# A change to a kernel

A Trainium2 kernel in raw Bass. Each change is traced through the code before it is run; then its result is given, and at the end why.

## The inputs

From the reference program:

~~~python
D_MODEL = 1024
BATCH = 1
SEQ = 256
DEPTH = 2
N_MIXERS = 2
HEAD_DIM = 64
N_HEADS = D_MODEL // HEAD_DIM
ATTN_WIDTH = N_HEADS * HEAD_DIM
ROPE_THETA = 10000.0
NORM_EPS = 1e-6
NSA_KV_HEADS = 2
NSA_GROUP = N_HEADS // NSA_KV_HEADS
NSA_KV_WIDTH = NSA_KV_HEADS * HEAD_DIM
NSA_BRANCHES = 3
CMP_LEN = 32
CMP_STRIDE = 16
CMP_HIDDEN = 256
SLC_LEN = 64
SLC_TOP = 16
WIN_LEN = 512
NSA_IN = ATTN_WIDTH + 6 * NSA_KV_WIDTH + ATTN_WIDTH + NSA_BRANCHES * N_HEADS
SLC_Q_BLOCK = 32
WIN_Q_BLOCK = 128
DIL_PATTERNS = ((128, 1), (512, 4), (2048, 16))
DIL_GROUP_HEADS = (N_HEADS - 2 * (N_HEADS // 3), N_HEADS // 3, N_HEADS // 3)
DIL_IN = 4 * ATTN_WIDTH
DIL_Q_BLOCK = 32
CHUNK = 64
Q_BLOCK = 128
NEG_INF = -1e30
LN_EPS = 1e-5
RMS_EPS = 1e-6
MLA_HEADS = 8
MLA_Q_RANK = 384
MLA_KV_RANK = 256
MLA_NOPE = 64
MLA_ROPE = 32
MLA_V = 64
SWA_HEADS = 8
SWA_KV_HEADS = 2
SWA_WINDOW = 128
SWA_LEFT_CHUNKS = SWA_WINDOW // CHUNK
FOX_HEADS = 8
CK_HEADS = 8
CK_LEFT_CHUNKS = 8
def setup_inputs(seed=0):
    out = dict(first_inputs(seed))
    for name, value in second_inputs(seed + 1).items():
        if name != "x":
            out[name + "_2"] = value
    return out
def setup_inputs(seed=0):
    import zlib
    import numpy as np
    out = dict(_drawn_inputs(seed))
    spreads = {}
    factors = {'norm_g': 4.83,
     'ada_b': 4.11,
     'nsa_pe_k': 8.0,
     'nsa_pe_v': 8.0,
     'nsa_ck_w1': 3.87,
     'nsa_ck_w2': 3.81,
     'ab_q_norm_2': 8.0,
     'ab_kv_norm_2': 8.0,
     'ab_sinks_2': 8.0,
     'cd_rel_bias_2': 7.991}
    for name, (base, spread) in spreads.items():
        noise = np.random.default_rng([zlib.crc32(name.encode()), seed]).standard_normal(out[name].shape)
        drawn = base * np.exp(spread * noise) if base else spread * noise
        out[name] = jnp.asarray(drawn.astype(out[name].dtype))
    for name, factor in factors.items():
        out[name] = (out[name] * factor).astype(out[name].dtype)
    return out
~~~

## The kernel

This version passes the check below. Parts that the changes do not touch are left out, as marked.

~~~python
from contextlib import ExitStack
import numpy as np
import concourse.bass as bass
from concourse import mybir
P = 128
D = 1024
T = 256
NT = T // P
KT = D // P
H = 16
DH = 64
HALF = DH // 2
SLOTS = 2
SLOT = 3072
ADA_C, ADA_W = 8, 384
ADA_EARLY = 6
ADA_PE = 4
NSA_C, NSA_W = 8, 358
DIL_C, DIL_W = 16, 256
AB_C, AB_W = 4, 360
# ... lines 21 to 27 stand in the diff
EPS_RMS = 1e-6
EPS_LN = 1e-5
ALPHA = 4.0 ** 0.25
SCALE = DH ** -0.5
# ... lines 32 to 48 left out
class Tally:
    def __init__(self, eng, own):
        self.eng, self.own, self.n, self.turns = eng, own, {}, None
    def mark(self, ins, sem):
        ins.then_inc(sem, 1)
        self.n[sem.name] = self.n.get(sem.name, 0) + 1
    def done(self, ins, sem=None):
        sem = self.own if sem is None else sem
# ... lines 57 to 72 left out
    shape = list(a.shape)
    shape[axis] = n
    return a.broadcast_to(shape)
def two_stacks(nc, a, out):
    with ExitStack() as ctx:
        def sem(name):
            return ctx.enter_context(nc.semaphore(name))
# ... lines 80 to 83 left out
        def sb(name, shape, dt=F32, over=None, skip=0):
# ... lines 85 to 93 left out
        tok = sb("tok", [P, NT, D])
# ... lines 95 to 107 left out
        acc = sb("acc", [P, 2, ADA_W], over="probT")
# ... lines 109 to 114 left out
        mod0 = sb("mod0", [P, 3 * D])
# ... lines 116 to 143 left out
        G = [ctx.enter_context(nc.psum_tensor(f"G{i}", [P, 512], F32)) for i in range(4)]
        S = [ctx.enter_context(nc.psum_tensor(f"S{i}", [P, 512], F32)) for i in range(2)]
        TB = [ctx.enter_context(nc.psum_tensor(f"T{i}", [P, 512], F32)) for i in range(2)]
# ... lines 147 to 161 left out
        blkT = u[:, 1, 2864:2864 + 960].rearrange("p (v c g n) -> p v c g n", v=2, c=16, g=2)
# ... lines 163 to 166 left out
        landed = [sem(f"slot{i}_landed") for i in range(SLOTS)]
        hi_done, lo_done = sem("hi_done"), sem("lo_done")
        used = sem("used")
        x_loaded, tab_loaded, small_loaded = sem("x_loaded"), sem("tab_loaded"), sem("small_loaded")
        ident_loaded = sem("ident_loaded")
        c_loaded, c_ready, cb_ready = sem("c_loaded"), sem("c_ready"), sem("cb_ready")
        mod0_loaded, mod1_loaded, swa_loaded, ck_loaded = (sem(n) for n in ("mod0_loaded", "mod1_loaded", "swa_loaded", "ck_loaded"))
        vec_loaded, vec_used = [sem("vec0_loaded"), sem("vec1_loaded")], sem("vec_used")
        consts_set, stored = sem("consts_set"), sem("stored")
        mod1_used, swa_used = sem("mod1_used"), sem("swa_used")
        dve_step, act_step, pool_step = sem("dve_step"), sem("act_step"), sem("pool_step")
        early_landed = [sem(f"early{m}_landed") for m in range(ADA_EARLY)]
        early, late = stage("ada_early", "summed full taken"), stage("ada_late", "begun summed full taken")
        norm = stage("norm", "var rstd ready")
        turn = stage("turn", "turned taken low")
        out_ready = sem("out_ready")
        proj = {n: stage(n, "full taken") for n in ("nsa_in", "dil_in", "ab_in", "uq", "ukv", "cd_in")}
        outp = stage("outp", "full taken")
        ffn = [stage(f"ffn{i}", "gu_hi gu_lo dn_hi dn_lo gu_full silu_done hidden high act_ready") for i in range(2)]
        att = stage("att", "scores maxes probs turns turned pv outs")
        nsa_s = stage("nsa", "pos_turned pos_taken cmp_sub cmp_summed kc_ready blocks hidden hidden_act hid_turned hid_taken hid8 kv_full kcT_ready vbd scored cmp_exp cmp_prob cmp_turned cmp_taken cmp_out rot_ready keys_ready gates_exp silu")
        dil_s = stage("dil", "rot_ready lse_in lse_out silu")
        ab_s = stage("ab", "c_ready nope rot_ready")
        cd_s = stage("cd", "f_in f_exp f_ln f_ready cum aug_ready flipped bias_ready")
# ... lines 191 to 209 stand in the diff
            return ring[:, n % SLOTS, 0:cols]
        def tiles_of(n, k, w):
            return slot_of(n, k * w).rearrange("p (k w) -> p k w", k=k)
        def wait_landed(eng, n, more=0):
            eng.wait_ge(landed[n % SLOTS], more * 16 + 16 * (n // SLOTS + 1))
        def norm_ready(i):
            return 2 * (i + 1 if i < 3 else i - 1)
        block = ctx.enter_context(nc.Block())
        group_of = {}
        for name, n0 in first.items():
# ... lines 220 to 294 stand in the diff
            pe.wait_ge(late["summed"], c + 1)
            if c > 0:
                pe.wait_ge(late["taken"], c)
            pe.matmul(bank[:, 0:ADA_W], ones[:], late_parts(c), start=True, stop=True).then_inc(late["full"], 1)
# ... lines 299 to 301 left out
        def plan_turn(name, groups, split=False):
# ... lines 303 to 306 left out
        def turned_all(name):
            groups, _, t0, l0, split = turns[name]
            return (turn["low"], l0 + len(groups)) if split else (turn["taken"], t0 + sum(len(takes) for _, takes in groups))
        def turned_tile(name, t):
            _, _, _, l0, _ = turns[name]
# ... lines 312 to 314 left out
        def turn_src(g, take):
            rows, cols, dst, n = take
            return TB[g % 2][rows[0]:rows[1], cols[0]:cols[1]].rearrange("p (n c) -> p n c", n=n)[:, :, P - dst.shape[2]:]
        def turn_pe(pe, name, ready=None, tile=None):
            groups, _, t0, l0, split = turns[name]
            for g, (srcs, takes) in of_tile(groups, tile):
# ... lines 321 to 324 left out
                for n, (src, width) in enumerate(srcs):
                    ins = pe.transpose(TB[g % 2][0:width, n * P:(n + 1) * P], src, ident)
# ... lines 327 to 333 left out
        def turn_low(dve, name, tile=None):
            groups, _, t0, _, _ = turns[name]
            for g, (srcs, takes) in of_tile(groups, tile):
                dve.wait_ge(turn["taken"], t0 + g + 1)
                rows, cols, dst, n = takes[0]
                low = dst_low[name][g]
                dve.tensor_tensor(low, turn_src(g, takes[0]), dst.bitcast(F32), ALU.subtract).then_inc(turn["low"], 1)
        def rotate(tl, dst, src, c, s, n, half, t, scratch, ready=None):
# ... lines 342 to 352 left out
        def rows_to(dst, src, per=4, width=P, t_n=NT):
# ... lines 354 to 367 left out
        def att_pe(pe, name, between=None):
            jobs, b0 = att_jobs[name], att_base[name]
            n = len(jobs)
            for i in range(n + 3):
                if i < n:
                    q, k, _, _ = jobs[i]
                    if i >= 2:
                        pe.wait_ge(att["maxes"], 2 * (b0 + i - 1))
                    pe.matmul(S[i % 2][:, 0:P], q[:, 0:P], k[:, 0:P], start=True, stop=True)
                    pe.matmul(S[i % 2][:, P:SW], q[:, P:T], k[:, 0:T], start=True, stop=True).then_inc(att["scores"], 1)
                    if between is not None:
                        between(i)
                if 2 <= i < n + 2:
                    j = i - 2
                    pe.wait_ge(att["probs"], 2 * (b0 + j) + 2)
                    if j >= 2:
                        pe.wait_ge(att["turned"], b0 + j - 1)
                    for b in range(3):
                        ins = pe.transpose(TB[j % 2][:, b * P:(b + 1) * P], prob[:, j % 3, 1 + b * P:1 + (b + 1) * P], ident)
                    ins.then_inc(att["turns"], 1)
                if i >= 3:
                    j = i - 3
                    v = jobs[j][2]
                    pe.wait_ge(att["turned"], b0 + j + 1)
                    if j >= 3:
                        pe.wait_ge(att["outs"], b0 + j - 2)
                    o = G[j % 3]
                    pt = probT[:, j % 3, :]
                    pe.matmul(o[:, 0:P], pt[:, 0:P], v[0], start=True, stop=True)
                    pe.matmul(o[:, P:2 * P], pt[:, P:2 * P], v[0], start=True, stop=False)
                    pe.matmul(o[:, P:2 * P], pt[:, 2 * P:SW], v[1], start=False, stop=True).then_inc(att["pv"], 1)
        def att_dve(dve, tl, name, bias_of, scale_of, take, sink=None, between=None):
# ... lines 400 to 478 left out
        qaug = tok[:, :, 0:8 * FOXW]
        kaug = rotk[:, :, 0:8 * FOXW]
        cd_rot = (rows_to(qT, blocks_of(qaug, FOXW), width=FOXW) + rows_to(kT, blocks_of(kaug, FOXW), width=FOXW)
                  + rows_to(q2T, blocks_of(u[:, :, 1544:2056])) + rows_to(q2T[:, 4:8, :], blocks_of(u[:, :, 2056:2568])))
        for name, groups in (("h0", turn_full), ("nsa_kc", nsa_kc), ("nsa_plain", nsa_plain), ("nsa_rot", nsa_rot), ("o0", turn_full),
                             ("h1", turn_full), ("dil_rot", dil_rot), ("o1", turn_full), ("x0", turn_resid), ("ab_c", ab_c),
# ... lines 485 to 490 stand in the diff
            pool.memset(ones[:], 1.0).then_inc(consts_set, 1)
            pool.memset(kc2[:], 0.0).then_inc(consts_set, 1)
            pool.wait_ge(consts_set, 3)
            tl = Tally(pool, pool_step)
            def load_vec(v):
                if v >= 2:
                    pool.wait_ge(vec_used, v - 1)
                pool.dma_start(vec[:, v % 2, :], a["vecs"][v:v + 1, :].rearrange("a d -> (a d)").partition_broadcast(P)).then_inc(vec_loaded[v % 2], 16)
            def rstd_of(i):
                for t in range(NT):
                    pool.wait_ge(norm["var"], 2 * i + t + 1)
                    pool.tensor_tensor(rstd[:, t:t + 1], var[:, t:t + 1], mhalf[:, t:t + 1], ALU.pow).then_inc(norm["rstd"], 1)
            def rotate_all(dst, lo, scratch, ready):
                for t in range(NT):
                    rotate(tl, dst[:, t, :].rearrange("p (h d) -> p h d", h=H), u[:, t, lo:lo + D].rearrange("p (h d) -> p h d", h=H),
                           cos, sin, H, HALF, t, scratch, ready)
            load_vec(0)
            rstd_of(0)
            load_vec(1)
            load_vec(2)
            for dst, src in ((mod1[:], a["ada_b"][1:2, :]), (mod0[:, ADA_EARLY * ADA_W:], a["ada_b"][0:1, ADA_EARLY * ADA_W:])):
# ... lines 512 to 522 stand in the diff
                for k in range(LATE_DVE, KT):
                    tl.done(pool.tensor_tensor(late_term, w[:, k, :], csil[:, k:k + 1].broadcast_to([P, ADA_W]), ALU.mult))
                    tl.done(pool.tensor_tensor(part, part, late_term, ALU.add), late["summed"] if k == KT - 1 else None)
            rstd_of(1)
            for dst, lo in ((tok, 0), (rotk, D)):
                pool.wait_ge(proj["dil_in"]["taken"], 2 * ((lo + D) // DIL_W))
# ... lines 529 to 542 left out
            for lo, base in ((0, P), (P, 0), (2 * P, P)):
                pool.dma_start(b8[:, :, lo:lo + P], bass.AP(tensor=rev.tensor, offset=base, ap=[[1, P], [rev.shape[1], 8], [1, P]])).then_inc(ck_loaded, 16)
# ... lines 545 to 552 left out
        def _(pe):
# ... lines 554 to 557 left out
            def gemm_chunk(name, st, m, j, w, n_k=KT, before_tile=None):
# ... lines 559 to 561 left out
                for t in range(NT):
                    if before_tile is not None:
                        before_tile(t)
                    for k in range(n_k):
                        ins = split_products(G[(j % 2) * 2 + t][:, 0:w], hTh[:, k, t * P:(t + 1) * P], hTl[:, k, t * P:(t + 1) * P],
# ... lines 567 to 598 left out
            def ffn_pe(name, st):
                def gate_up(b, s):
                    pe.wait_ge(st["gu_lo"], s + 1)
                    for part in range(2):
                        bank = S[b][:, part * T:(part + 1) * T]
                        for k in range(KT):
# ... lines 605 to 607 left out
                            ins = pe.matmul(bank, wlo[b][:, at], hTh[:, k, :], start=False, stop=(k == KT - 1))
                    ins.then_inc(st["gu_full"], 1)
                def down(b, s, start, stop):
                    pe.wait_ge(st["dn_lo"], s + 1)
                    pe.wait_ge(st["act_ready"], s + 1)
                    for t in range(NT):
                        for half in range(2):
                            at = slice(2 * KT * P + half * 512, 2 * KT * P + (half + 1) * 512)
                            ts = slice(t * P, (t + 1) * P)
                            ins = split_products(G[2 * t + half][:], acth[:, b, ts], actl[:, b, ts], whi[b][:, at], wlo[b][:, at], start, stop)
# ... lines 618 to 621 left out
                with pe.Fori(0, (FF_STEPS - 2) // 2) as i:
                    for j in range(2):
                        s = i * 2 + (1 + j)
                        pe.wait_ge(st["hidden"], s)
# ... lines 626 to 628 left out
            def norm_tiles(i, per_tile=2):
                def ready(g):
                    if g % per_tile == 0:
                        pe.wait_ge(norm["ready"], norm_ready(i) - 1 + g // per_tile)
# ... lines 633 to 635 left out
            for m in range(ADA_EARLY):
                if m >= 2:
                    pe.wait_ge(early["taken"], m - 1)
                bank = S[m % 2][:, 0:ADA_W]
                pe.wait_ge(early_landed[m], 16)
# ... lines 641 to 643 left out
                pe.wait_ge(early["summed"], m + 1)
                pe.matmul(bank, ones[:], acc[:, m % 2, :], start=False, stop=True).then_inc(early["full"], 1)
            pe.wait_ge(ident_loaded, 16)
            st = proj["nsa_in"]
            for m in range(NSA_C):
# ... lines 649 to 656 stand in the diff
                        ins = pe.transpose(TB[0][:, v * 16:(v + 1) * 16], pe_rows[:, v, :], ident[0:16, 0:16])
                    ins.then_inc(nsa_s["pos_turned"], 1)
# ... lines 659 to 672 stand in the diff
            turn_pe(pe, "nsa_plain")
            pe.wait_ge(nsa_s["hidden_act"], 2)
            for v in range(2):
                for mh in range(2):
                    at = (2 * v + mh) * 2 * NCMP
                    ins = pe.transpose(G[3][:, at:at + 2 * NCMP], hidr[:, v, mh * P:(mh + 1) * P], ident[0:2 * NCMP, 0:2 * NCMP])
            ins.then_inc(nsa_s["hid_turned"], 1)
            pe.wait_ge(nsa_s["hid_taken"], 1)
            for mh in range(2):
                ins = pe.matmul(S[0][:, 0:2 * NCMP], w2[:, mh, 0:P], hid[:, 0, mh, :], start=(mh == 0), stop=(mh == 1))
            ins.then_inc(nsa_s["kv_full"], 1)
            pe.wait_ge(*turned_all("nsa_plain"))
            pe.wait_ge(nsa_s["kcT_ready"], 4)
            for t in range(NT):
                for pr in range(H // 2):
                    ins = pe.matmul(G[2 * t + pr // 4][:, (pr % 4) * P:(pr % 4 + 1) * P], q2T[:, pr, t * P:(t + 1) * P],
                                    kc2[:, pr // 4, :], start=True, stop=True)
            ins.then_inc(nsa_s["scored"], 1)
            pe.wait_ge(nsa_s["hid8"], 4)
            for g in range(2):
                for mh in range(2):
                    ins = pe.matmul(S[1][0:8 * NCMP, g * DH:(g + 1) * DH], hid8[:, g, mh, :], w2[:, mh, P:3 * DH],
                                    start=(mh == 0), stop=(mh == 1))
            ins.then_inc(nsa_s["kv_full"], 1)
# ... lines 697 to 699 left out
            pe.wait_ge(*turned_all("nsa_rot"))
            pe.wait_ge(nsa_s["cmp_prob"], 1)
            for b in range(4):
                ins = pe.transpose(TB[0][0:8 * NCMP, b * P:(b + 1) * P], sc[:, b * 8:(b + 1) * 8, :], ident)
            ins.then_inc(nsa_s["cmp_turned"], 1)
            pe.wait_ge(nsa_s["cmp_taken"], 1)
            pe.wait_ge(nsa_s["vbd"], 2)
# ... lines 707 to 721 stand in the diff
            pe.wait_ge(ab_s["c_ready"], 1)
            turn_pe(pe, "ab_c")
            pe.wait_ge(*turned_all("ab_c"))
            pe.wait_ge(proj["ab_in"]["taken"], 2 * AB_C)
            wide("uq", proj["uq"], 0, 3, 384)
            pe.wait_ge(proj["uq"]["taken"], 4)
            wide("ukv", proj["ukv"], 3, 2, 512)
            pe.wait_ge(ab_s["rot_ready"], 1)
            pe.wait_ge(ab_s["nope"], 4)
            pe.wait_ge(proj["ukv"]["taken"], 4)
            turn_pe(pe, "ab_rot")
            pe.wait_ge(*turned_all("ab_rot"))
# ... lines 734 to 736 left out
            pe.wait_ge(*turned_all("f0"))
            ffn_pe("ffn0", ffn[0])
            gemm("cd_in", proj["cd_in"], CD_C, CD_W, 0, "x1", norm_tiles(6))
            pe.wait_ge(proj["cd_in"]["taken"], 2 * CD_C)
            pe.wait_ge(ck_loaded, 48)
            for h in range(8):
                if h >= 4:
                    pe.wait_ge(cd_s["bias_ready"], h - 3)
                pe.matmul(G[h % 4][:, 0:SW], table("flip"), bias8[:, h * SW:(h + 1) * SW], start=True, stop=True).then_inc(cd_s["flipped"], 1)
# ... lines 746 to 749 left out
            pe.matmul(S[0][:, 8:16], ones[:], f[:, 0:8], start=False, stop=True).then_inc(cd_s["cum"], 1)
            pe.wait_ge(cd_s["aug_ready"], 1)
            pe.wait_ge(proj["cd_in"]["taken"], 2 * CD_C)
            turn_pe(pe, "cd_rot")
            pe.wait_ge(*turned_all("cd_rot"))
# ... lines 755 to 757 left out
            pe.wait_ge(*turned_all("f1"))
            ffn_pe("ffn1", ffn[1])
        @block.scalar
        def _(sc_e):
            tl = Tally(sc_e, act_step)
            sc_e.dma_start(csil, a["c"]).then_inc(c_loaded, 16)
# ... lines 764 to 776 stand in the diff
                sc_e.copy(whi[(k0 + j) % 2][:, 0:cols], raw).then_inc(hi_done, 1)
            def take_chunk(name, st, q, j, w):
                at = q * (2 * w) + j * w
                for t in range(NT):
                    if t == 0:
                        sc_e.wait_ge(st["full"], q * 2 + j + 1)
                    else:
                        sc_e.wait_ge(used, q * 2 + (split0[name] + j + 1))
                    dst = u[:, t, at:at + w] if isinstance(at, int) else u[:, t, bass.ds(at, w)]
                    sc_e.copy(dst, G[j * 2 + t][:, 0:w]).then_inc(st["taken"], 1)
# ... lines 787 to 820 left out
            def ffn_act(name, turn_name, st):
                n0, k0 = first[name], split0[name]
# ... lines 823 to 833 left out
                def silu(q, b):
                    sc_e.wait_ge(st["gu_full"], q * 2 + b + 1)
                    sc_e.activation(sil[:, b, :], S[b][:, 0:T], ACT.Silu).then_inc(st["silu_done"], 1)
                def high_act(q, b):
                    sc_e.wait_ge(st["hidden"], q * 2 + b + 1)
                    sc_e.copy(acth[:, b, :], act[:, b, :]).then_inc(st["high"], 1)
# ... lines 840 to 852 left out
                    silu(q, 0)
                    high_act(q, 0)
                    high_dn(q, 1)
# ... lines 856 to 862 stand in the diff
                sc_e.wait_ge(nsa_s["hidden"], 2 * v + 2)
                sc_e.activation(hidr[:, v, :], S[v][0:2 * NCMP, 0:256], ACT.Silu).then_inc(nsa_s["hidden_act"], 1)
            sc_e.wait_ge(early["full"], ADA_EARLY)
            nsa_high(0)
            sc_e.dma_start(tab[:, P:], a["tables"][:, P:]).then_inc(tab_loaded, 16)
            for dst, src in ((q_gain, a["q_norm"]), (kv_gain, a["kv_norm"]), (sinks, a["sinks"]), (forget, a["b_forget"])):
                sc_e.dma_start(dst, src.partition_broadcast(P)).then_inc(small_loaded, 16)
# ... lines 870 to 937 left out
            sc_e.activation(fox[:, 1, :], fox[:, 1, :], ACT.Ln, bias=1.0).then_inc(cd_s["f_ln"], 1)
# ... lines 939 to 944 left out
        def _(dve):
            tl = Tally(dve, dve_step)
            done = tl.done
            TT, STT, TS = dve.tensor_tensor, dve.scalar_tensor_tensor, dve.tensor_scalar
            def note(signal):
                done(dve.tensor_copy(scm[:, 0:1], mv[:, 0, 0:1]), signal)
            def ada_sum(raw, m):
                w = raw[:, 0:KT * ADA_W].rearrange("p (k w) -> p k w", k=KT)
                part = acc[:, m % 2, :]
                done(TS(part, w[:, ADA_PE, :], csil[:, ADA_PE:ADA_PE + 1], None, ALU.mult))
                for k in range(ADA_PE + 1, KT):
                    done(STT(part, w[:, k, :], csil[:, k:k + 1], part, ALU.mult, ALU.add), early["summed"] if k == KT - 1 else None)
            def ada_take(m):
# ... lines 958 to 965 stand in the diff
            def moments(src, t, pieces, layer_norm, eps):
                for c, piece in enumerate(src):
                    done(dve.bn_stats(bstat[:, t, c, :], piece))
                done(dve.bn_aggr(mv[:, t, :], bstat[:, t, 0:pieces, :]))
                v, mean = var[:, t:t + 1], mv[:, t, 0:1]
                if layer_norm:
                    done(TS(v, mv[:, t, 1:2], eps, None, ALU.add), norm["var"])
# ... lines 973 to 984 left out
            def ada_norm(i, mod, t):
                done(TT(tok[:, t, :], x[:, t, :], mod[:, D:2 * D], ALU.mult))
                dve.wait_ge(norm["rstd"], 2 * i + t + 1)
                done(STT(tok[:, t, :], tok[:, t, :], rstd[:, t:t + 1], mod[:, 0:D], ALU.mult, ALU.add), norm["ready"])
            def layer_norm(i, g, b, pieces, t):
                moments([], t, pieces, True, EPS_LN)
                done(STT(x[:, t, :], x[:, t, :], mv[:, t, 0:1], g, ALU.subtract, ALU.mult))
                dve.wait_ge(norm["rstd"], 2 * i + t + 1)
# ... lines 993 to 997 left out
            def project_out(i, name, gatev, between, finish, turn_name):
                turn_low(dve, f"o{i}")
                low(name, 0, 1, KT * OUT_W)
                for m in range(OUT_C):
                    for t in range(NT):
# ... lines 1003 to 1006 left out
                        cols = slice(m * OUT_W, (m + 1) * OUT_W)
                        y, part = G[(m % 2) * 2 + t][:, 0:OUT_W], x[:, t, cols]
# ... lines 1009 to 1026 left out
            def ffn_dve(i, name, turn_name):
# ... lines 1028 to 1031 left out
                def hidden(q, b):
# ... lines 1033 to 1045 left out
            def ffn_out(name, finish, turn_name=None):
                dve.wait_ge(used, split0[name] + FF_STEPS)
                for t in range(NT):
                    for half in range(2):
                        part = x[:, t, half * 512:(half + 1) * 512]
# ... lines 1051 to 1064 left out
            for m in range(ADA_EARLY):
                dve.wait_ge(early_landed[m], 16)
                ada_sum(early_raw[m], m)
                if m == 1:
                    dve.wait_ge(x_loaded, 16)
                    for t in range(NT):
                        moments([x[:, t, c * 512:(c + 1) * 512] for c in range(2)], t, 2, False, EPS_RMS)
                    dve.wait_ge(mod0_loaded, 16)
                if m >= 1:
                    ada_take(m - 1)
            ada_take(ADA_EARLY - 1)
            scale_gain(mod0)
# ... lines 1077 to 1115 stand in the diff
                kd = kdup[:, t, :].rearrange("p (n two d) -> p n two d", n=4, two=2)
                for lo, n in ((256, 0), (512, 2)):
                    rotate(tl, kd[:, n:n + 2, 0, :], u[:, t, lo:lo + P].rearrange("p (g d) -> p g d", g=2), cos, sin, 2, HALF, t, flat)
                done(dve.tensor_copy(kd[:, :, 1, :], kd[:, :, 0, :]), nsa_s["keys_ready"])
            nsa_low(5)
            dve.wait_ge(*turned_all("nsa_kc"))
            for v in range(2):
                for g in range(2):
                    for far in range(2):
                        src = a2[:, v, g, 16 * far:16 * far + 240].rearrange("p (n b two) -> p b n two", two=2, b=8)[:, :, :, 0]
                        done(TT(blkT[:, v, far * 8:far * 8 + 8, g, :], src, over(peT[:, v, far * 8:far * 8 + 8], 2, NCMP), ALU.add), nsa_s["blocks"])
            nsa_low(6)
# ... lines 1128 to 1135 stand in the diff
                    rows = slice(odd * DH, (odd + 1) * DH)
                    done(dve.tensor_copy(kc2[rows, g, odd * NCMP:(odd + 1) * NCMP], S[0][rows, g * NCMP:(g + 1) * NCMP]), nsa_s["kcT_ready"])
            dve.wait_ge(nsa_s["rot_ready"], NT)
            for g in range(2):
                for mh in range(2):
                    done(dve.tensor_copy(hid8[:, g, mh, :].rearrange("p (r n) -> p r n", r=8),
                                         over(hid[:, 1, mh, g * NCMP:(g + 1) * NCMP], 1, 8)), nsa_s["hid8"])
# ... lines 1143 to 1156 left out
            for t in range(NT):
                part = sc[:, t * H:(t + 1) * H, :]
# ... lines 1159 to 1167 left out
            dve.wait_ge(*turned_all("nsa_rot"))
# ... lines 1169 to 1173 left out
            def add_gated(j, o, r):
                h, branch = j % H, 1 + j // H
                done(TT(r, r, gates[:, :, h, branch], ALU.mult))
                for t in range(NT):
                    dst = tok[:, t, h * DH:(h + 1) * DH]
                    ins = STT(dst, o[:, t, :], r[:, t:t + 1], dst, ALU.mult, ALU.add)
# ... lines 1180 to 1193 stand in the diff
            gate_out(u[:, :, 1792:2816])
            low("nsa_out", 0, 0, KT * OUT_W)
            def norm_1(t):
                moments([], t, 4, False, EPS_RMS)
                ada_norm(1, mod1, t)
            project_out(0, "nsa_out", mod0[:, 2 * D:3 * D], lambda: low("dil_in", 0, 0, KT * DIL_W), norm_1, "h1")
            turn_low(dve, "h1", 1)
            low("dil_in", 0, 1, KT * DIL_W)
# ... lines 1202 to 1207 stand in the diff
            group = [g for g, n in enumerate(groups) for _ in range(n)]
            dve.wait_ge(*turned_all("dil_rot"))
            top, share = glse[:, 6, 0:NT], glse[:, 5, 0:6].rearrange("p (t g) -> p t g", t=NT)
# ... lines 1211 to 1246 left out
            for i, (lo, w, gain) in enumerate(latents):
                for t in range(NT):
                    moments([u[:, t, lo:lo + w]], t, 1, False, EPS_RMS)
                for t in range(NT):
                    dve.wait_ge(norm["rstd"], 2 * (3 + i) + t + 1)
                    ins = STT(tok[:, t, lo:lo + w], u[:, t, lo:lo + w], rstd[:, t:t + 1], gain, ALU.mult, ALU.mult)
# ... lines 1253 to 1378 left out
        "ada_w0": tiles(v["ada_w"][0], ADA_W), "ada_w1": tiles(v["ada_w"][1], ADA_W), "ada_b": v["ada_b"],
        "nsa_w_in": tiles(np.concatenate([v["nsa_w_in"][0][:, D:D + NSA_Q], v["nsa_w_in"][0][:, 0:D], v["nsa_w_in"][0][:, D + NSA_Q:]], axis=1), NSA_W),
# ... lines 1381 to 1384 left out
        "nsa_w_out": tiles(v["nsa_w_out"][0], OUT_W),
        "dil_w_in": tiles(v["dil_w_in"][0], DIL_W), "dil_w_out": tiles(v["dil_w_out"][0], OUT_W),
        "ab_w_in": tiles(v["ab_w_in_2"][0], AB_W), "ab_w_uq": tiles(v["ab_w_uq_2"][0], 768),
        "ab_w_ukv": tiles(v["ab_w_ukv_2"][0], 1024), "ab_w_out": tiles(v["ab_w_out_2"][0], OUT_W),
        "cd_w_in": tiles(v["cd_w_in_2"][0], CD_W), "cd_w_out": tiles(v["cd_w_out_2"][0], OUT_W),
        "ffn0": ffn_steps(v["ffn_w_gate_2"][0], v["ffn_w_up_2"][0], v["ffn_w_down_2"][0]),
        "ffn1": ffn_steps(v["ffn_w_gate_2"][1], v["ffn_w_up_2"][1], v["ffn_w_down_2"][1]),
# ... lines 1392 to 1404 left out
~~~

## The check

Each version is built for the chip and then run in the instruction-level simulator with its race detector on. The run must end, and the outputs must be finite and agree with the reference within bounds. A version can fail by a data race, a semaphore race, a deadlock, NaN or inf, wrong values, a read of memory that it has not written, or a refusal by the build. The simulator fills memory that was never written with NaN and refuses most reads of bytes that still belong to an earlier tile. The race detector takes semaphore waits and drains, with what follows from them, as order. Queue order serves between TensorE's matmuls and transposes, except in the row-tile case below; on another engine it does not order a compute instruction's write after an earlier compute instruction's read, whatever the distance. It also counts as data races, when nothing orders them, two engines on one PSUM bank and 32-partition quadrant, reads included; two matmuls from different row tiles of one tiling mode into one bank and quadrant; and two Pool instructions in which different Q7 cores both read or both write the same 16 partitions, the cores being counted from each operand's start partition. A wait on an engine's compute instruction covers its earlier compute instructions. Most reads of SBUF or PSUM bytes last written under another tensor's name are refused, padding included.

## Change 1, to the kernel above

~~~diff
--- before.py
+++ after.py
@@ -21,7 +21,7 @@
 CD_C, CD_W = 10, 308
 OUT_C, OUT_W = 4, 256
 LATE = 2 * ADA_C - ADA_EARLY
-LATE_FIRST = 3
+LATE_NSA = 8
 NSA_Q = 768
 FF_STEPS = 22
 NCMP = 15
@@ -191,19 +191,20 @@
         first, n_items = {}, 0
         split0, part0 = {}, {}
         n_split = n_part = 0
-        for name, count in (("nsa_in", NSA_C), ("w1", 4), ("late", LATE), ("nsa_out", OUT_C),
-                            ("dil_in", DIL_C), ("dil_out", OUT_C), ("ab_in", AB_C), ("uq", 1), ("ukv", 1),
+        for name, count in (("nsa_in", NSA_C), ("w1", 2), ("late", LATE_NSA), ("nsa_out", OUT_C),
+                            ("dil_in", DIL_C), ("late_gate", LATE - LATE_NSA), ("dil_out", OUT_C), ("ab_in", AB_C), ("uq", 1), ("ukv", 1),
                             ("ab_out", OUT_C), ("ffn0", FF_STEPS), ("cd_in", CD_C), ("cd_out", OUT_C), ("ffn1", FF_STEPS)):
             first[name] = n_items
             n_items += count
-            if name not in ("late", "w1"):
+            if name not in ("w1", "late", "late_gate"):
                 split0[name] = n_split
                 n_split += count
                 if not name.startswith("ffn"):
                     part0[name] = n_part
                     n_part += count
-        head = ("nsa nsa late nsa late nsa late nsa w1 nsa w1 nsa w1 nsa w1" + " late" * (LATE - LATE_FIRST)).split()
-        nsa_item, w1_item, late_item = ([n for n, kind in enumerate(head) if kind == what] for what in ("nsa", "w1", "late"))
+        late_item = [first["late"] + c for c in range(LATE_NSA)] + [first["late_gate"] + c for c in range(LATE - LATE_NSA)]
+        w1_early = [u[:, :, 1792:2816].rearrange("p t (k w) -> p t k w", k=4), tok[:].rearrange("p t (k w) -> p t k w", k=4)]
+        w1_early_landed = [sem("w1_0_landed"), sem("w1_1_landed")]
         early_raw = [ring[:, 0, :], ring[:, 1, :]] + [sb(f"early{i}", [P, SLOT], over=o, skip=s)[:]
                                                       for i, (o, s) in enumerate((("whi0", 0), ("wlo0", 0), ("qT", 0), ("qT", 4 * SLOT)))]
         def slot_of(n, cols):
@@ -220,75 +221,25 @@
             for n in range(n0, n_items):
                 group_of[n] = name
         def released(n):
-            if n in nsa_item:
-                return lo_done, nsa_item.index(n) + 1
-            if n in w1_item:
-                return nsa_s["hidden"], w1_item.index(n) + 1
             if n in late_item:
                 return late["summed"], late_item.index(n) + 1
             name = group_of[n]
             m = n - first[name]
+            if name == "w1":
+                return nsa_s["hidden"], m + 3
             if name.startswith("ffn"):
                 return ffn[int(name[3:])]["dn_lo"], m + 1
             return lo_done, part0[name] + m + 1
-        @block.sync
-        def _(sp):
-            def fetch(n, src, cols):
-                sp.wait_ge(*(released(n - SLOTS) if n >= SLOTS else (early["full"], n + 1)))
-                sp.dma_start(slot_of(n, cols), src).then_inc(landed[n % SLOTS], 16)
-            def group(name, srcs, cols):
-                n0, count = first[name], srcs.shape[0]
-                for j in range(min(SLOTS, count)):
-                    fetch(n0 + j, srcs[j], cols)
-                if count > 2 * SLOTS:
-                    with sp.Fori(1, count // SLOTS) as i:
-                        for j in range(SLOTS):
-                            done, value = released(n0 + j)
-                            sp.wait_ge(done, i * SLOTS + (value - SLOTS))
-                            sp.dma_start(slot_of(n0 + j, cols), srcs[i * SLOTS + j]).then_inc(landed[(n0 + j) % SLOTS], 16)
-                else:
-                    for j in range(SLOTS, count):
-                        fetch(n0 + j, srcs[j], cols)
-            for m in range(ADA_EARLY):
-                sp.dma_start(early_raw[m][:, 0:KT * ADA_W], a["ada_w0"][m]).then_inc(early_landed[m], 16)
-                if m == 1:
-                    sp.dma_start(x[:], a["x"].rearrange("b (t p) d -> p (b t) d", p=P)).then_inc(x_loaded, 16)
-                if m == 2:
-                    bias = a["ada_b"][0:1, 0:ADA_EARLY * ADA_W].rearrange("a d -> (a d)")
-                    sp.dma_start(mod0[:, 0:ADA_EARLY * ADA_W], bias.partition_broadcast(P)).then_inc(mod0_loaded, 16)
-            for n in range(len(head)):
-                if n in nsa_item:
-                    fetch(n, a["nsa_w_in"][nsa_item.index(n)], KT * NSA_W)
-                elif n in w1_item:
-                    fetch(n, a["cmp_w1"][w1_item.index(n)], 2048)
-                else:
-                    c = late_item.index(n)
-                    fetch(n, a["ada_w0"][ADA_EARLY + c] if c < LATE - ADA_C else a["ada_w1"][c - (LATE - ADA_C)], KT * ADA_W)
-            group("nsa_out", a["nsa_w_out"], KT * OUT_W)
-            group("dil_in", a["dil_w_in"], KT * DIL_W)
-            group("dil_out", a["dil_w_out"], KT * OUT_W)
-            group("ab_in", a["ab_w_in"], KT * AB_W)
-            group("uq", a["ab_w_uq"], 3 * 768)
-            group("ukv", a["ab_w_ukv"], 2 * 1024)
-            group("ab_out", a["ab_w_out"], KT * OUT_W)
-            group("ffn0", a["ffn0"], 3072)
-            group("cd_in", a["cd_w_in"], KT * CD_W)
-            group("cd_out", a["cd_w_out"], KT * OUT_W)
-            group("ffn1", a["ffn1"], 3072)
-            for t in range(NT):
-                sp.wait_ge(norm["ready"], norm_ready(8) - 1 + t)
-                sp.dma_start(out[:, t * P:(t + 1) * P, :].rearrange("b p d -> p (b d)"), x[:, t, :]).then_inc(stored, 16)
-            sp.wait_ge(stored, 16 * NT)
         LATE_BANK, LATE_DVE, LATE_BUFS = 3, 3, 5
         late_acc = [u[:, b // 3, 2864 + (b % 3) * ADA_W:2864 + (b % 3 + 1) * ADA_W] for b in range(LATE_BUFS + 1)]
         late_term = late_acc.pop()
         late_dst = ([mod0[:, m * ADA_W:(m + 1) * ADA_W] for m in range(ADA_EARLY, ADA_C)]
                     + [mod1[:, m * ADA_W:(m + 1) * ADA_W] for m in range(ADA_C)])
         def late_round(i, step, lag):
-            c = LATE_FIRST + (i - lag) // step
-            return c if i >= lag and (i - lag) % step == 0 and c < LATE else None
+            c = (i - lag) // step
+            return c if i >= lag and (i - lag) % step == 0 and c < LATE_NSA else None
         def late_parts(c):
-            return late_acc[(c - LATE_FIRST) % LATE_BUFS] if c >= LATE_FIRST else acc[:, c % 2, :]
+            return late_acc[c % LATE_BUFS] if c < LATE_NSA else acc[:, c % 2, :]
         def late_sum(pe, c, bank):
             if c is None:
                 return
@@ -485,6 +436,63 @@
                              ("ab_rot", ab_rot), ("o2", turn_full), ("f0", turn_resid), ("x1", turn_resid), ("cd_rot", cd_rot),
                              ("o3", turn_full), ("f1", turn_resid)):
             plan_turn(name, groups, name in dst_low)
+        @block.sync
+        def _(sp):
+            def fetch(n, src, cols):
+                sp.wait_ge(*(released(n - SLOTS) if n >= SLOTS else (early["full"], n + 1)))
+                sp.dma_start(slot_of(n, cols), src).then_inc(landed[n % SLOTS], 16)
+            def group(name, srcs, cols):
+                n0, count = first[name], srcs.shape[0]
+                for j in range(min(SLOTS, count)):
+                    fetch(n0 + j, srcs[j], cols)
+                if count > 2 * SLOTS:
+                    with sp.Fori(1, count // SLOTS) as i:
+                        for j in range(SLOTS):
+                            done, value = released(n0 + j)
+                            sp.wait_ge(done, i * SLOTS + (value - SLOTS))
+                            sp.dma_start(slot_of(n0 + j, cols), srcs[i * SLOTS + j]).then_inc(landed[(n0 + j) % SLOTS], 16)
+                else:
+                    for j in range(SLOTS, count):
+                        fetch(n0 + j, srcs[j], cols)
+            for m in range(ADA_EARLY):
+                sp.dma_start(early_raw[m][:, 0:KT * ADA_W], a["ada_w0"][m]).then_inc(early_landed[m], 16)
+                if m == 1:
+                    sp.dma_start(x[:], a["x"].rearrange("b (t p) d -> p (b t) d", p=P)).then_inc(x_loaded, 16)
+                if m == 2:
+                    bias = a["ada_b"][0:1, 0:ADA_EARLY * ADA_W].rearrange("a d -> (a d)")
+                    sp.dma_start(mod0[:, 0:ADA_EARLY * ADA_W], bias.partition_broadcast(P)).then_inc(mod0_loaded, 16)
+            def fetch_w1(i):
+                sp.dma_start(w1_early[i], a["cmp_w1"][i].rearrange("p (t k w) -> p t k w", t=2, k=4)).then_inc(w1_early_landed[i], 16)
+            for n in range(NSA_C):
+                fetch(n, a["nsa_w_in"][n], KT * NSA_W)
+                if n == 1:
+                    fetch_w1(0)
+                if n == 3:
+                    sp.wait_ge(*turned_all("h0"))
+                    fetch_w1(1)
+            for i in range(2):
+                fetch(first["w1"] + i, a["cmp_w1"][2 + i], 2048)
+            def fetch_late(c):
+                fetch(late_item[c], a["ada_w0"][ADA_EARLY + c] if c < LATE - ADA_C else a["ada_w1"][c - (LATE - ADA_C)], KT * ADA_W)
+            for c in range(LATE_NSA):
+                fetch_late(c)
+            group("nsa_out", a["nsa_w_out"], KT * OUT_W)
+            group("dil_in", a["dil_w_in"], KT * DIL_W)
+            for c in range(LATE_NSA, LATE):
+                fetch_late(c)
+            group("dil_out", a["dil_w_out"], KT * OUT_W)
+            group("ab_in", a["ab_w_in"], KT * AB_W)
+            group("uq", a["ab_w_uq"], 3 * 768)
+            group("ukv", a["ab_w_ukv"], 2 * 1024)
+            group("ab_out", a["ab_w_out"], KT * OUT_W)
+            group("ffn0", a["ffn0"], 3072)
+            group("cd_in", a["cd_w_in"], KT * CD_W)
+            group("cd_out", a["cd_w_out"], KT * OUT_W)
+            group("ffn1", a["ffn1"], 3072)
+            for t in range(NT):
+                sp.wait_ge(norm["ready"], norm_ready(8) - 1 + t)
+                sp.dma_start(out[:, t * P:(t + 1) * P, :].rearrange("b p d -> p (b d)"), x[:, t, :]).then_inc(stored, 16)
+            sp.wait_ge(stored, 16 * NT)
         @block.gpsimd
         def _(pool):
             pool.memset(mhalf[:], -0.5).then_inc(consts_set, 1)
@@ -512,11 +520,11 @@
                 pool.dma_start(dst, src.rearrange("a d -> (a d)").partition_broadcast(P)).then_inc(mod1_loaded, 16)
             pool.wait_ge(tab_loaded, 16)
             pool.wait_ge(proj["nsa_in"]["taken"], 2 * -(-(NSA_Q + D) // NSA_W))
+            pool.wait_ge(nsa_s["hidden"], 2)
             pool.wait_ge(nsa_s["keys_ready"], NT)
             rotate_all(tok, NSA_Q, flat, nsa_s["rot_ready"])
-            tl.n[late["summed"].name] = LATE_FIRST
-            for c in range(LATE_FIRST, LATE):
-                pool.wait_ge(late["begun"], c - LATE_FIRST + 1)
+            for c in range(LATE_NSA):
+                pool.wait_ge(late["begun"], c + 1)
                 n = late_item[c]
                 wait_landed(pool, n)
                 w, part = tiles_of(n, KT, ADA_W), late_parts(c)
@@ -649,8 +657,6 @@
                 if m >= 2:
                     pe.wait_ge(st["taken"], 2 * (m - 1))
                 gemm_chunk("nsa_in", st, m, m, NSA_W, before_tile=turn_first("nsa_in", "h0", norm_tiles(0)) if m == 0 else None)
-                if 1 <= m <= LATE_FIRST:
-                    late_sum(pe, m - 1, S[(m - 1) % 2])
                 if m == 3:
                     pe.wait_ge(small_loaded, 16 * SMALL_LOADS)
                     for v in range(2):
@@ -659,14 +665,16 @@
                     pe.wait_ge(nsa_s["kc_ready"], 1)
                     pe.wait_ge(nsa_s["pos_taken"], 1)
                     turn_pe(pe, "nsa_kc")
-                if m >= 4:
+                for i in {4: (0,), 5: (1,), 7: (2, 3)}.get(m, ()):
                     pe.wait_ge(nsa_s["blocks"], 8)
-                    v, kh = (m - 4) // 2, m % 2
-                    n = w1_item[m - 4]
-                    wait_landed(pe, n)
-                    w1 = tiles_of(n, 8, 256)
+                    v, kh = i // 2, i % 2
+                    if i < 2:
+                        pe.wait_ge(w1_early_landed[i], 16)
+                    else:
+                        wait_landed(pe, first["w1"] + i - 2)
                     for c in range(8):
-                        ins = pe.matmul(S[v][0:2 * NCMP, 0:256], blkT[:, v, kh * 8 + c, :, :], w1[:, c, :],
+                        w1 = w1_early[i][:, c // 4, c % 4, :] if i < 2 else tiles_of(first["w1"] + i - 2, 8, 256)[:, c, :]
+                        ins = pe.matmul(S[v][0:2 * NCMP, 0:256], blkT[:, v, kh * 8 + c, :, :], w1,
                                         start=(kh == 0 and c == 0), stop=(kh == 1 and c == 7))
                     ins.then_inc(nsa_s["hidden"], 1)
             pe.wait_ge(st["taken"], 2 * NSA_C)
@@ -707,15 +715,18 @@
             for b in range(4):
                 pe.matmul(G[b][:], pcT[:, b, :], vbd[:, b % 2, :], start=True, stop=True).then_inc(nsa_s["cmp_out"], 1)
             pe.wait_ge(nsa_s["cmp_summed"], 4)
-            att_pe(pe, "nsa", lambda i: late_sum(pe, late_round(i, 4, 4), G[LATE_BANK]))
+            att_pe(pe, "nsa", lambda i: late_sum(pe, late_round(i, 4, 1), G[LATE_BANK]))
             def project_out(i, name):
                 gemm(name, outp, OUT_C, OUT_W, i * 2 * OUT_C, f"o{i}",
                      lambda g: pe.wait_ge(out_ready, 2 * i + g // 2 + 1) if g % 2 == 0 else None)
             project_out(0, "nsa_out")
             gemm("dil_in", proj["dil_in"], DIL_C, DIL_W, 0, "h1", norm_tiles(1))
             pe.wait_ge(proj["dil_in"]["taken"], 2 * DIL_C)
+            for c in range(LATE_NSA, LATE):
+                late_sum(pe, c, S[c % 2])
             turn_pe(pe, "dil_rot", lambda g: pe.wait_ge(dil_s["rot_ready"], g // 2 + 1))
             pe.wait_ge(*turned_all("dil_rot"))
+            pe.wait_ge(late["taken"], LATE)
             att_pe(pe, "dil")
             project_out(1, "dil_out")
             gemm("ab_in", proj["ab_in"], AB_C, AB_W, 0, "x0", norm_tiles(2))
@@ -764,13 +775,10 @@
             sc_e.dma_start(ident, a["tables"][:, 0:P]).then_inc(ident_loaded, 16)
             sc_e.wait_ge(c_loaded, 16)
             tl.done(sc_e.activation(csil, csil, ACT.Silu), c_ready)
-            def high(name, q, j, cols, n=None):
+            def high(name, q, j, cols):
                 n0, k0 = first[name], split0[name]
-                if n is None:
-                    n = n0 + j
-                    sc_e.wait_ge(landed[n % 2], q * 16 + 16 * (n // 2 + 1))
-                else:
-                    wait_landed(sc_e, n)
+                n = n0 + j
+                sc_e.wait_ge(landed[n % 2], q * 16 + 16 * (n // 2 + 1))
                 if not isinstance(q, int) or k0 + 2 * q + j >= 2:
                     sc_e.wait_ge(used, q * 2 + (k0 + j - 1))
                 raw = ring[:, n % 2, 0:cols]
@@ -856,7 +864,7 @@
                 silu(FF_STEPS // 2 - 1, 1)
                 high_act(FF_STEPS // 2 - 1, 1)
             def nsa_high(m):
-                high("nsa_in", m // 2, m % 2, KT * NSA_W, nsa_item[m])
+                high("nsa_in", m // 2, m % 2, KT * NSA_W)
             def nsa_take(m):
                 take_chunk("nsa_in", proj["nsa_in"], m // 2, m % 2, NSA_W)
             def hidden_act(v):
@@ -958,8 +966,8 @@
                 dve.wait_ge(early["full"], m + 1)
                 dst = mod0[:, m * ADA_W:(m + 1) * ADA_W]
                 done(TT(dst, dst, S[m % 2][:, 0:ADA_W], ALU.add), early["taken"])
-            def low(name, q, j, cols, n=None):
-                n, k = first[name] + j if n is None else n, split0[name] + j
+            def low(name, q, j, cols):
+                n, k = first[name] + j, split0[name] + j
                 dve.wait_ge(hi_done, q * 2 + (part0[name] + j + 1))
                 raw = ring[:, n % 2, 0:cols]
                 TT(wlo[k % 2][:, 0:cols], raw, whi[k % 2][:, 0:cols].bitcast(F32), ALU.subtract).then_inc(lo_done, 1)
@@ -1077,39 +1085,32 @@
             def late_begin(c):
                 n = late_item[c]
                 wait_landed(dve, n)
-                if c >= LATE_FIRST + LATE_BUFS:
+                if c >= LATE_BUFS:
                     dve.wait_ge(late["full"], c - LATE_BUFS + 1)
-                w, part, blocks = tiles_of(n, KT, ADA_W), late_parts(c), KT if c < LATE_FIRST else LATE_DVE
+                w, part, blocks = tiles_of(n, KT, ADA_W), late_parts(c), KT if c >= LATE_NSA else LATE_DVE
                 done(TS(part, w[:, 0, :], csil[:, 0:1], None, ALU.mult))
                 for k in range(1, blocks):
                     done(STT(part, w[:, k, :], csil[:, k:k + 1], part, ALU.mult, ALU.add),
-                         None if k < blocks - 1 else late["summed" if c < LATE_FIRST else "begun"])
+                         None if k < blocks - 1 else late["summed" if c >= LATE_NSA else "begun"])
             def late_take(c, bank):
                 dve.wait_ge(late["full"], c + 1)
                 done(TT(late_dst[c], late_dst[c], bank[:, 0:ADA_W], ALU.add), late["taken"])
             def nsa_low(m):
-                low("nsa_in", m // 2, m % 2, KT * NSA_W, nsa_item[m])
+                low("nsa_in", m // 2, m % 2, KT * NSA_W)
             ada_norm(0, mod0, 0)
             nsa_low(0)
             turn_low(dve, "h0", 0)
             ada_norm(0, mod0, 1)
             turn_low(dve, "h0", 1)
             nsa_low(1)
-            late_begin(0)
             nsa_low(2)
-            dve.wait_ge(mod1_loaded, 32)
-            for c in range(1, LATE_FIRST):
-                late_take(c - 1, S[(c - 1) % 2])
-                if c == 2:
-                    nsa_low(3)
-                late_begin(c)
+            nsa_low(3)
             dve.wait_ge(proj["nsa_in"]["taken"], 2 * 3)
             for t in range(NT):
                 ins = dve.tensor_copy(kcdup[:, t, :].rearrange("p (n two d) -> p n two d", n=4, two=2),
                                       over(u[:, t, 0:256].rearrange("p (n d) -> p n d", n=4), 2, 2))
                 done(ins, nsa_s["kc_ready"] if t == 1 else None)
             nsa_low(4)
-            late_take(LATE_FIRST - 1, S[(LATE_FIRST - 1) % 2])
             dve.wait_ge(tab_loaded, 16)
             dve.wait_ge(small_loaded, 16 * SMALL_LOADS)
             for t in range(NT):
@@ -1128,8 +1129,8 @@
             nsa_low(7)
             done(TS(negsink[:], sinks, -1.0, None, ALU.mult))
             dve.wait_ge(nsa_s["hidden"], 4)
-            late_begin(LATE_FIRST)
-            late_begin(LATE_FIRST + 1)
+            late_begin(0)
+            late_begin(1)
             dve.wait_ge(nsa_s["kv_full"], 1)
             for g in range(2):
                 for odd in range(2):
@@ -1180,14 +1181,15 @@
                     tl.mark(ins, tl.own if t == 0 else att["outs"])
             def late_steps(i):
                 c = late_round(i, 5, 2)
-                if c is not None and c + 3 < LATE:
+                if c is not None and c + 3 < LATE_NSA:
                     late_begin(c + 3)
-                c = late_round(i - 1, 4, 4)
+                c = late_round(i - 1, 4, 1)
                 if c is not None:
                     late_take(c, G[LATE_BANK])
-                if c == LATE - 1:
+                if c == LATE_NSA - 1:
                     scale_gain(mod1)
-            late_begin(LATE_FIRST + 2)
+            dve.wait_ge(mod1_loaded, 32)
+            late_begin(2)
             attention("nsa", lambda i: table("causal"), add_gated, between=late_steps)
             dve.wait_ge(att["outs"], att_base["nsa"] + 2 * H)
             dve.wait_ge(nsa_s["silu"], 1)
@@ -1202,6 +1204,11 @@
             with dve.Fori(1, DIL_C // 2) as i:
                 for j in range(2):
                     low("dil_in", i, j, KT * DIL_W)
+            tl.n[late["summed"].name] = LATE_NSA
+            for c in range(LATE_NSA, LATE):
+                late_begin(c)
+            for c in range(LATE_NSA, LATE):
+                late_take(c, S[c % 2])
             low("dil_out", 0, 0, KT * OUT_W)
             groups = (6, 5, 5)
             offs = (0, 6, 11, 16)
~~~

### Trace

1. The hunks in order.
- Constants: `LATE_FIRST = 3` becomes `LATE_NSA = 8`; `LATE` stays 10.
- Item table: `w1` shrinks to 2, `late` to 8, and a new `late_gate` of 2 sits after `dil_in`. `head` goes; `w1_early` (views of `u` and `tok`) and two semaphores arrive.
- `released` gets a `w1` case. The sync block moves below `plan_turn`.
- `late_round` and `late_parts` are rebased.
- Pool: a wait on `hidden` 2, and the late loop runs c = 0..7.
- PE: the early `late_sum` calls go, the w1 matmuls are re-timed, the attention lag is 1, and two `late_sum` calls on `S` follow `dil_in`.
- ACT and DVE: `high`/`low` lose `n`. DVE late work moves into attention and after the `dil_in` lows.

2. Item numbers: `nsa_in` 0-7, `w1` 8-9, `late` 10-17, `nsa_out` 18-21, `dil_in` 22-37, `late_gate` 38-39, `dil_out` 40-43, `ab_in` 44. Old `nsa_out` began at 22 and old `ab_in` at 46, so parities are kept. `high("nsa_in", m//2, m%2)` waits `landed[m%2]` for 16*(m//2+1): m=0 gives 16, m=5 gives 48, m=7 gives 64. Slots 0 and 1 hold exactly the even and odd items, so the formula agrees with `fetch`. `low` waits `hi_done` 2q+j+1 = m+1 and uses `wlo[m%2]`, as required.

3. Does each fetch wait for the right release? Item 8 waits `released(6)` = `lo_done` 7, and item 9 waits 8. Item 10 waits `released(8)` = `hidden` 3, item 11 `hidden` 4. PE increments `hidden` for i=0,1 (early copies), then i=2 (item 8) and i=3 (item 9), so m+3 is exact. Item 12 waits `summed` 1; item 18 waits `summed` 7. Item 38 waits `lo_done` 12+15=27, item 39 waits 28, and items 40 and 41 wait `summed` 9 and 10. Each matches the last reader of its slot.

4. Can `w1_early[0]` in `u[:, :, 1792:2816]` be overwritten before PE reads it? Chunk 4 of `nsa_in` writes columns 1432-1789; chunk 5 writes 1790-2147. The i=0 matmuls are issued after chunk 4 and before chunk 5. ACT's take of chunk 5 waits `full` 6, whose matmul is later on PE, where completion is in program order. The DMA and the takes therefore have order on both sides. `blkT` starts at 2864, outside the span. The read `w1_early[i][:, c // 4, c % 4, :]` inverts `(t k w)` with 8 blocks of 256. The DMA writes all 2048 columns under the name `u`, and PE waits 16 on its own semaphore.

5. `w1_early[1]` lands in `tok`, which held the first norm's output. SP waits `turned_all("h0")`, which for a split turn is `turn["low"]`; these come after the takes, hence after the PE transposes that read `tok`. The next printed writer is Pool's `rotate_all(tok, ...)`. The old wait on 12 takes covers only chunk 5, whose matmuls precede i=1. Would Pool overwrite weights being read? The added `pool.wait_ge(nsa_s["hidden"], 2)` answers that, since `hidden` 2 is carried by the last i=1 matmul. `kcdup` and `kdup` are defined in lines left out.

6. w1 timing: S[0] gets i=0 with start at m=4, and i=1 with stop at m=5. S[1] gets i=2,3 at m=7. Before i=0, PE waits `blocks` 8, from DVE after its `early` reads of S, so neither S bank has a pending reader. ACT's `hidden_act(v)` waits `hidden` 2 and 4, reached after m=5 and m=7 as before. Could the early loads cause a cycle? SP at n=3 waits only for the h0 lows, which DVE finishes before `nsa_low(1)`, and item 3 already needed that low. `nsa_low(5)` needs `used` 4 through ACT, which PE has given before its `blocks` wait. No cycle.

7. Late rounds in attention, 32 jobs. PE `late_round(i, 4, 1)`: i=1 gives c=0, i=13 gives 3, i=29 gives 7. DVE takes at i=2, 14 and 30. DVE begins 0, 1, 2 beforehand, then 3 at i=2, 4 at 7, 5 at 12, 6 at 17, 7 at 22. PE needs `summed` c+1 at 4c+1, and the matching begin comes earlier (c=7: 22 against 29; c=3: 2 against 13). Item 10+c needs `summed` c-1; for begin(3) that is Pool's c=1, already begun. Begin(5) waits `full` 1, given at PE i=1, and begin(7) waits `full` 3, given at i=9. Whether `att_dve` calls `between` at i=30 stands in omitted lines, yet 30 is a job index under 32.

8. Buffers: bufs 0-2 lie in `u[:, 0]`; bufs 3, 4 and `late_term` overlie `blkT`. Pool writes `late_term` only after `begun` 1, which follows DVE's wait on `hidden` 4, the last `blkT` read. Bank G[3] was last used by the compressed output; PE waits `cmp_summed` 4 before attention, and attention outputs use G[0..2]. Each `late_sum` waits `taken` c.

9. Is `late["summed"]` ambiguous with two engines incrementing it? Pool gives 1..8 from a Tally starting at 0, which suits the removed preset. DVE sets its Tally to 8 and gives 9 and 10. By then DVE has passed `late_take(7)`, which waits `full` 8, and PE gave that after `summed` 8. The increments are ordered, and PE's waits 1..8 cannot be met by DVE.

10. Modulation data: `late_dst` 0,1 finish `mod0`; 2..7 fill `mod1` columns 0-2303, covering the 0:2D that `ada_norm` reads. `scale_gain(mod1)` runs at c=7. This is the same six-block state in which `scale_gain(mod0)` runs. Blocks 8 and 9 fill 2304-3071, the rest of the gate, before DVE reaches output projection 1. `mod1_loaded` 32 precedes every take and covers both bias DMAs.

11. Late gate: DVE begins 8 and 9 into `acc[:, 0]` and `acc[:, 1]`, over `probT`. Attention's pv reads are finished, as DVE waited its outputs and the later projection. PE adds into S[0] and S[1], waiting `summed` 9/`taken` 8, then 10/9. DVE takes 8 and 9 in between, in matching order. PE's `pe.wait_ge(late["taken"], LATE)` stands before dilated attention writes S, and `probT` is rewritten only after PE transposes issued later than these matmuls. If ACT runs the first `dil_out` highs before its last `dil_in` take, it needs `summed` 9 and 10, which DVE reaches without that take. Nothing closes a loop.

12. Other tensors over `probT` are in omitted lines; the printed ones show no conflict. Operands stay fp32 in SBUF for PE, and two more semaphores are a small addition.

13. Weighing up: no printed count, slot or bank disagrees. The riskiest new access is the DMA of compression weights into `tok`, closed before it by `sp.wait_ge(*turned_all("h0"))` and after it by `pool.wait_ge(nsa_s["hidden"], 2)`. The remaining risk is an unseen alias of `tok`, `u` or `probT`. The forecast is that the version will pass.

Verdict before the run: it passes the check (chance of passing: 80 in 100).

### Result

The version passed the check.

## Why change 1 passed

A near version failed with a data race:

~~~text
PsumBankConflict: PSUM bank conflict (core 0): PE WRITE(S1) and the earlier DVE READ(S1) both use PSUM bank 5, partitions 0-31, and nothing orders them: the earlier instruction is DVE instruction #497 and engine PE is only synchronized with DVE instructions through #496.
Prior Instruction I-6830 : DVE TensorTensor wait:S[ada_late_full]>=10 out=[dt.float32@bias8_74_set+2688:[[3072, 128], [1, 384]]] in=[dt.float32@bias8_74_set+2688:[[3072, 128], [1, 384]], dt.float32@S1_set:[[512, 128], [1, 384]]] op=AluOpType.add  update:S[ada_late_taken]++1
[cut]
~~~

From that version to this one:

~~~diff
--- before.py
+++ after.py
@@ -727,4 +727,5 @@
             turn_pe(pe, "dil_rot", lambda g: pe.wait_ge(dil_s["rot_ready"], g // 2 + 1))
             pe.wait_ge(*turned_all("dil_rot"))
+            pe.wait_ge(late["taken"], LATE)
             att_pe(pe, "dil")
             project_out(1, "dil_out")
~~~

The easiest place to break is the handover of `S` in the dilated mixer. PE now puts the two gate blocks there with `late_sum(pe, c, S[c % 2])`, and DVE reads them in `late_take(c, S[c % 2])`. Block 8 uses S[0] and block 9 uses S[1]. `late_sum` for 9 waits `late["taken"]` 9, which covers the read of S[0]. No later `late_sum` covers the read of S[1], and `att_pe` waits on `maxes` only `if i >= 2`, so its first two jobs write S[0] and S[1] unguarded. `pe.wait_ge(late["taken"], LATE)`, a wait for 10, closes that gap.

The near version lacks only this line. Its message names a DVE add that waited `ada_late_full` 10 and read S1: the take of block 9. PE was synchronized through #496, one short of that read, #497. The PE write is likely the i = 1 score matmul; the printed part gives no id for it. The waits on `turned_all("dil_rot")` did not cover the read either, as that run shows.

The deciding rule is that two engines on one PSUM bank and quadrant need order. The message, the stated check and the Trainium skill's PSUM page agree on it.

The trace in hindsight. The forecast was right. Step 11 decided it: the `taken` wait "stands before dilated attention writes S", and gives the right counts before it: `summed` 9 and `taken` 8 for block 8, then 10 and 9 for block 9. It did not say that `att_pe` leaves its first two jobs unguarded, and step 13 ranked the load into `tok` as riskier, a load that the near version's message does not concern.



Recounting holds: `lo_done` 27 and 28 for items 38 and 39, begins at 2, 7, 12, 17, 22, and `mod1` columns 0-2303.

Steps 5, 7 and 12 left doubts on omitted lines (`kcdup`, the `between` call at 30, aliases of `probT`). The pass settles them for the simulator; the chip is not run.

To carry over. When work that alternates PSUM banks is moved in front of a loop whose first rounds write those banks without a wait, check that the last reader of each bank is waited for: here the chain's own waits cover every read but the last.
